# A change to a kernel

A Trainium2 kernel in raw Bass. Each change is traced through the code before it is run; then its result is given, and at the end why.

## The inputs

From the reference program:

~~~python
D_MODEL = 1024
BATCH = 1
SEQ = 512
DEPTH = 2
GRID_W = 64
CTX_LEN = 256
NORM_EPS = 1e-6
HEAD_DIM = D_MODEL // 16
GLA_HEADS = 4
GLA_DV = HEAD_DIM
GLA_DK = HEAD_DIM // 2
GLA_GATE_RANK = 16
GLA_TAU = 16.0
GLA_CHUNK = 64
NAT_HEADS = 4
NAT_DH = HEAD_DIM
NAT_WIN_R = 8
NAT_WIN_C = 16
DIFF_HEADS = 4
DIFF_DH = HEAD_DIM
Q_BLOCK = 128
ROPE_BASE = 10000.0
PEER_HEADS = 8
PEER_NKEYS = 128
PEER_EXPERTS = PEER_NKEYS * PEER_NKEYS
PEER_QDIM = 128
PEER_HALF = PEER_QDIM // 2
PEER_TOPK = 16
PEER_TOKEN_BLOCK = 128
GLA_WIDTH = GLA_HEADS * GLA_DV
NAT_WIDTH = NAT_HEADS * NAT_DH
DIFF_WIDTH = DIFF_HEADS * 2 * DIFF_DH
MIX_WIDTH = GLA_WIDTH + NAT_WIDTH + DIFF_WIDTH
PROJ_SIZES = (GLA_HEADS * GLA_DK, GLA_HEADS * GLA_DK, GLA_WIDTH, GLA_WIDTH, GLA_GATE_RANK, GLA_GATE_RANK,
              NAT_WIDTH, NAT_WIDTH, NAT_WIDTH, DIFF_WIDTH, DIFF_WIDTH, DIFF_WIDTH)
PROJ_WIDTH = sum(PROJ_SIZES)
kernel_name = "hybrid_gla_natten_diffattn_peer_dit"
def setup_inputs(seed: int = 0) -> dict:
    key = jax.random.key(seed)
    ks = jax.random.split(key, 21)
    D = D_MODEL
    def nrm(k, shape, s):
        return jax.random.normal(k, shape, jnp.float32) * s
    return {
        "x": nrm(ks[0], (BATCH, SEQ, D), 1.0),
        "c": nrm(ks[1], (BATCH, D), 1.0),
        "ctx": nrm(ks[2], (BATCH, CTX_LEN, D), 1.0),
        "c_ctx": nrm(ks[3], (D,), 1.0),
        "ada_w": nrm(ks[4], (DEPTH, D, 6 * D), 0.5 * D ** -0.5),
        "ada_b": nrm(ks[5], (DEPTH, 6 * D), 0.01),
        "norm1_g": 1.0 + nrm(ks[6], (DEPTH, D), 0.02),
        "norm2_g": 1.0 + nrm(ks[7], (DEPTH, D), 0.02),
        "w_in": nrm(ks[8], (DEPTH, D, PROJ_WIDTH), D ** -0.5),
        "gla_gate_up": nrm(ks[9], (DEPTH, 2, GLA_GATE_RANK, GLA_HEADS * GLA_DK), GLA_GATE_RANK ** -0.5),
        "gla_gate_b": 1.0 + nrm(ks[10], (DEPTH, 2, GLA_HEADS * GLA_DK), 0.1),
        "gla_norm_g": 1.0 + nrm(ks[11], (DEPTH, GLA_WIDTH), 0.02),
        "nat_rpb": nrm(ks[12], (DEPTH, NAT_HEADS, 2 * NAT_WIN_R - 1, 2 * NAT_WIN_C - 1), 0.1),
        "diff_lambda": nrm(ks[13], (DEPTH, 4, DIFF_DH), 0.1),
        "diff_norm_g": 1.0 + nrm(ks[14], (DEPTH, DIFF_WIDTH), 0.02),
        "w_out": nrm(ks[15], (DEPTH, MIX_WIDTH, D), MIX_WIDTH ** -0.5),
        "peer_wq": nrm(ks[16], (DEPTH, D, PEER_HEADS * PEER_QDIM), D ** -0.5),
        "peer_subkeys": nrm(ks[17], (DEPTH, 2, PEER_NKEYS, PEER_HALF), PEER_HALF ** -0.5),
        "peer_u": nrm(ks[18], (DEPTH, PEER_EXPERTS, D), D ** -0.5),
        "peer_v": nrm(ks[19], (DEPTH, PEER_EXPERTS, D), PEER_HEADS ** -0.5),
        "final_g": 1.0 + nrm(ks[20], (D,), 0.02),
    }
def setup_inputs(seed=0):
    import zlib
    import numpy as np
    out = dict(_drawn_inputs(seed))
    spreads = {}
    factors = {'ada_b': 3.184,
     'norm1_g': 5.821,
     'norm2_g': 15.387,
     'gla_gate_b': 5.074,
     'gla_norm_g': 8.0,
     'nat_rpb': 8.0,
     'diff_lambda': 5.866,
     'diff_norm_g': 37.867,
     'final_g': 8.747}
    for name, (base, spread) in spreads.items():
        noise = np.random.default_rng([zlib.crc32(name.encode()), seed]).standard_normal(out[name].shape)
        drawn = base * np.exp(spread * noise) if base else spread * noise
        out[name] = jnp.asarray(drawn.astype(out[name].dtype))
    for name, factor in factors.items():
        out[name] = (out[name] * factor).astype(out[name].dtype)
    return out
~~~

## The kernel

This version passes the check below. Parts that the changes do not touch are left out, as marked.

~~~python
from contextlib import ExitStack
from math import exp as _exp
import numpy as np
import concourse.bass as bass
from concourse import mybir
ALU = mybir.AluOpType
ACT = mybir.ActivationFunctionType
F32 = mybir.dt.float32
U8 = mybir.dt.uint8
U32 = mybir.dt.uint32
AX_X = mybir.AxisListType.X
P = 128
# ... lines 13 to 31 left out
LEVEL_GROUPS = [LEVELS[0:4], LEVELS[4:7]]
# ... lines 33 to 46 left out
def shape_constants():
# ... lines 48 to 64 left out
    return {
        "rope": rope.reshape(SEQ, 128), "levels": levels.reshape(P, len(LEVELS) * P),
        "small": np.concatenate([np.eye(P, dtype=np.float32), block, window, iota], axis=1),
# ... lines 68 to 107 left out
class Chain:
    def __init__(self, eng, sem):
        self.eng, self.sem, self.count = eng, sem, 0
    def mark(self, ins):
        self.count += 1
        ins.then_inc(self.sem, 1)
        return self.count
# ... lines 115 to 137 left out
def setup(nc, m, PR, HT, first_w, scratch):
    with Stage(nc, "setup") as st:
# ... lines 140 to 148 left out
        tr = st.ps("tr", [P, 512])
# ... lines 150 to 156 left out
        with nc.Block() as block:
            @block.sync
            def _(sp):
# ... lines 160 to 162 left out
                sp.dma_start(m.small[:, :], m.c_small).then_inc(consts, 16)
# ... lines 164 to 197 left out
            def _(pe):
                pe.wait_ge(silu_ready, 1)
                pe.wait_ge(consts, 16)
                nc.tensor.transpose(tr[:, 0:2 * KD], silu_rows[:], m.small[0:2 * KD, 0:2 * KD]).then_inc(silu_tr, 1)
# ... lines 202 to 217 left out
            def _(dve):
# ... lines 219 to 222 left out
                nc.vector.tensor_copy(m.silu[:].rearrange("p s k -> p (s k)"), tr[:, 0:2 * KD]).then_inc(silu_col, 1)
                dve.wait_ge(consts, 16)
                for strip in range(4):
                    for stream in range(2):
                        one = m.small[32 * strip:32 * strip + 2, 32 * strip + 1 - stream:32 * strip + 2 - stream]
# ... lines 228 to 243 left out
def norm_modulate(nc, m, l, gain, which, t0, t1, HT, st, block, ht, rows_of, H=None, after=None, ready=False):
# ... lines 245 to 248 left out
    tr = st.ps("htr", [P, 2, 2, 512])
# ... lines 250 to 265 left out
    def _(act):
# ... lines 267 to 273 left out
        for i, t in enumerate(tiles):
            act.wait_ge(trs, i + 1)
            nc.scalar.activation(HT[:, 0:4, t * P:(t + 1) * P], tr[:, i % 2, 0].rearrange("p (k n) -> p k n", n=P),
                                 ACT.Copy).then_inc(ev0, 1)
    @block.vector
    def _(dve):
# ... lines 280 to 293 left out
        def evacuate(i):
            t = tiles[i]
            dve.wait_ge(trs, i + 1)
            nc.vector.tensor_copy(HT[:, 4:8, t * P:(t + 1) * P],
                                  tr[:, i % 2, 1].rearrange("p (k n) -> p k n", n=P)).then_inc(ev1, 1)
# ... lines 299 to 323 left out
    def _(pe):
        for i, t in enumerate(tiles):
# ... lines 326 to 329 left out
            for k in range(KD):
                mm = nc.tensor.transpose(tr[:, i % 2, k // 4, (k % 4) * P:(k % 4 + 1) * P],
                                         h[:, i % 2 if own else t, k * P:(k + 1) * P], m.ident)
# ... lines 333 to 518 left out
def build(nc, a, out, stop=None, keep=None):
# ... lines 520 to 523 left out
    m.c_small, m.c_rope, m.c_levels = a["small"], a["rope"], a["levels"]
# ... lines 525 to 527 left out
    with ExitStack() as ctx:
# ... lines 529 to 532 left out
        m.X = sb("X", [P, NT, D])
        m.silu = sb("silu", [P, 2, KD])
        m.ssq = sb("ssq", [P, NT])
        m.first_stat = sb("firststat", [P, 3, NT])
        m.rstat = sb("rstat", [P, 4, NT * HEADS])
        m.small = sb("small", [P, SMALL])
        m.pad = sb("rpbpad", [DEPTH * HEADS * 15, P])
        m.rpb_in = ctx.enter_context(nc.semaphore("rpb_in"))
        m.ident = m.small[:, 0:P]
        m.block = m.small[:, P:P + 256]
        m.window = m.small[:, P + 256:P + 256 + GRID_W]
        m.iota = m.small[:, P + 256 + GRID_W:SMALL]
        m.ug = [ctx.enter_context(nc.semaphore(f"u_rows{i}")) for i in range(RING)]
        m.hg = [ctx.enter_context(nc.semaphore(f"head_rows{i}")) for i in range(HEAD_RING - RING)]
        m.vg = [ctx.enter_context(nc.semaphore(f"v_rows{i}")) for i in range(RING)]
        m.first_w = [ctx.enter_context(nc.semaphore(f"first_w{i}")) for i in range(PROJ_RING[0])]
        m.kept_in = [ctx.enter_context(nc.semaphore(f"kept{i}")) for i in range(len(KEPT_COLUMNS))]
        for l in range(DEPTH):
            layer(nc, m, l, stop, out)
            if stop is not None:
                return
def layer(nc, m, l, stop, out):
    t0 = CT if l == DEPTH - 1 else 0
    with nc.sbuf_tensor(f"Y{l}", [P, NT, D], F32) as Y:
        with nc.sbuf_tensor(f"PR{l}", [P, NT, PROJ], F32) as PR:
            with nc.sbuf_tensor(f"HT{l}", [P, KD, TOK], F32) as HT, nc.sbuf_tensor(f"W{l}", [P, PROJ_RING[l], KD, 512], F32) as w:
                if l == 0:
                    setup(nc, m, PR, HT, w, Y)
                project(nc, m, l, HT, PR, w, Y)
                if stop == "proj":
                    return
            gla(nc, m, l, PR, Y)
            if stop == "gla":
                return
            neighbourhood(nc, m, l, PR, Y)
            if stop == "nat":
                return
            differential(nc, m, l, PR, Y)
            if stop == "diff":
                return
        experts(nc, m, l, t0, Y, out)
def bcast(ap, at, n):
    dims = [list(x) for x in ap.ap]
    return bass.AP(ap.tensor, ap.offset, dims[:at] + [[0, n]] + dims[at:])
def stretch(ap, n):
    dims = [list(x) for x in ap.ap]
    assert dims[-1][1] == 1
    return bass.AP(ap.tensor, ap.offset, dims[:-1] + [[0, n]])
# ... lines 581 to 586 stand in the diff
    tiles = list(range(t0, NT))
    T = len(tiles)
    items = [(n, g) for n in range(T) for g in range(2)]
    BUFS = 3
    copies_by = [sum(len(LEVEL_GROUPS[g]) for _, g in items[:i]) for i in range(len(items) + 1)]
    head_rows = [slice(32 * h, 32 * h + 32) for h in range(HEADS)]
    steps = [(d, n) for n in range(NT - 1) for d in range(2)]
    turns = [[(0, n) for n in range(4)], [(1, n) for n in range(4)], [(0, 4), (1, 4)]]
    with Stage(nc, f"gla{l}") as st:
        KQ = st.sb("KQ", [P, 2, TOK])
        B = st.sb("B", [P, 2, NT, P + 1])
        QW = st.sb("QW", [P, 2, TOK])
        S = st.sb("S", [P, 2, NT, 256])
        up, brow, bcol = st.sb("up", [32, 2, P]), st.sb("brow", [2, P]), st.sb("bcol", [P, 2])
        GT = st.sb("GT", [32, TOK])
        a, e, g = st.sb("a", [P, 2, TOK]), st.sb("e", [P, 2, TOK]), st.sb("g", [P, 2, TOK])
        run_on, tot = st.sb("runon", [P, NT, P + 1]), st.sb("tot", [P, 2, NT])
        KN = st.sb("KN", [P, 2, NT - 1, P])
        warm = st.sb("warm", [P, 1])
        masks = st.sb("masks", [P, len(LEVELS), P], U8)
        F = st.sb("F", [P, BUFS, 2, 4, P])
        logs = F[:, 1:3].rearrange("p b x n i -> p (b x n i)")[:, 0:2 * NT * (P + 1)].rearrange("p (d t s) -> p d t s", d=2, t=NT)
        Q = st.sb("Q", [P, 2, HEADS, P])
        A = st.sb("A", [P, 2, HEADS, P])
        banks = st.ps("banks", [P, 8, 512])
        Z = banks[:, 0:4].rearrange("p (d b) n -> p d (b n)", d=2)
        sc, own, O = banks[:, 0:4], banks[:, 4:6], banks[:, 6:8]
        small, blank, cleared, zeroed, loaded, reset = (st.sem(x) for x in (
            "small", "blank", "cleared", "zeroed", "loaded", "reset"))
        btr, bready, gtrs, gts, ktrs, qtrs, evk, evq = (st.sem(x) for x in (
            "btr", "bready", "gtrs", "gts", "ktrs", "qtrs", "evk", "evq"))
        zs, absz, lows, expz, lns, chain, scans, args = (st.sem(x) for x in (
            "zs", "absz", "lows", "expz", "lns", "chain", "scans", "args"))
        exits, tots, entries, kw, qw, kwtr, kn, upd, us = (st.sem(x) for x in (
            "exits", "tots", "entries", "kw", "qw", "kwtr", "kn", "upd", "us"))
        subs, absd, decays, tables, scs, cps, own_q, owns, own_copied, outs, ev = (st.sem(x) for x in (
            "subs", "absd", "decays", "tables", "scores", "copies", "ownq", "owns", "owncopied", "outs", "ev"))
        first_subs, turned_nat, nat_ev = st.sem("firstsubs"), st.sem("turnednat"), st.sem("natev")
        def nat_bank(c):
            return banks[:, 2 * c:2 * c + 2].rearrange("p b n -> p (b n)")
        def differences(eng, i, last):
            n, grp = items[i]
            t = tiles[n]
            for lv, s in enumerate(LEVEL_GROUPS[grp]):
                for d in range(2):
                    b = B[:, d, t, 1 - d:P + 1 - d].rearrange("p (n a s) -> p n a s", a=2, s=s)
                    border = b[:, :, 0:1, s - 1:s] if d == 0 else b[:, :, 1:2, 0:1]
                    ins = eng.tensor_tensor(halves(F[:, i % BUFS, d, lv], s, 4 * P * (1 - 2 * d)), b,
                                            stretch(bcast(border[:, :, 0], 2, 2), s), ALU.subtract)
            ins.then_inc(last, 1)
        with nc.Block() as block:
            @block.sync
            def _(sp):
                sp.dma_start(brow[:], m.a["gla_gate_b"][l]).then_inc(small, 16)
                sp.wait_ge(blank, 1)
                for d in range(2):
                    sp.dma_start(up[16 * d:16 * d + 16, d], m.a["gla_gate_up"][l, d]).then_inc(small, 16)
# ... lines 644 to 659 left out
            def _(pe):
                def keys_and_queries(first, last):
                    for x, (c0, sem, done) in enumerate(((GK, ktrs, evk), (GQ, qtrs, evq))):
                        if first:
                            pe.wait_ge(done, 1)
                        for t in range(first, last):
                            mm = nc.tensor.transpose(banks[:, 6 + x, (t - first) * P:(t - first + 1) * P], PR[:, t, c0:c0 + P], m.ident)
                        mm.then_inc(sem, 1)
                for half in range(2):
                    for t in range(4 * half, min(4 * half + 4, NT)):
                        mm = nc.tensor.transpose(banks[0:32, 4 + half, (t % 4) * P:(t % 4 + 1) * P], PR[:, t, GG:GG + 32], m.ident)
                    mm.then_inc(gtrs, 1)
                keys_and_queries(0, 4)
                pe.wait_ge(small, 48)
                nc.tensor.transpose(banks[:, 2, 0:2], brow[:], m.small[0:2, 0:2]).then_inc(btr, 1)
                pe.wait_ge(gts, 2)
                for d in range(2):
                    if d:
                        pe.wait_ge(bready, 1)
                    nc.tensor.matmul(Z[:, d, 0:512], up[:, d], GT[:, 0:512], start=True, stop=True)
                    nc.tensor.matmul(Z[:, d, 512:TOK], up[:, d], GT[:, 512:TOK], start=True, stop=True).then_inc(zs, 1)
                keys_and_queries(4, NT)
                if l:
                    pe.wait_ge(m.kept_in[1], 16 * AHEAD)
                for x, c0 in enumerate((NK, NQ)):
                    for c in range(2):
                        if x == 0:
                            pe.wait_ge(lows, c + 1)
                        else:
                            pe.wait_ge(nat_ev, c + 1)
                        for t in range(t0 if x else 0, NT):
                            mm = nc.tensor.transpose(nat_bank(c)[:, t * P:(t + 1) * P], PR[:, t, c0 + c * P:c0 + (c + 1) * P], m.ident)
                        mm.then_inc(turned_nat, 1)
                def own_scores(n):
                    t = tiles[n]
                    pe.wait_ge(own_q, n + 1)
                    if n >= 2:
                        pe.wait_ge(own_copied, n - 1)
                    nc.tensor.matmul(own[:, n % 2], KQ[:, 0, t * P:(t + 1) * P], Q[:, n % 2].rearrange("p h i -> p (h i)"),
                                     start=True, stop=True).then_inc(owns, 1)
                def scores(i):
                    pe.wait_ge(tables, i + 1)
                    if i:
                        pe.wait_ge(cps, copies_by[i])
                    else:
                        pe.wait_ge(nat_ev, 4)
                    for lv in range(len(LEVEL_GROUPS[items[i][1]])):
                        for h, rows in enumerate(head_rows):
                            mm = nc.tensor.matmul(sc[:, h, lv * P:(lv + 1) * P], F[rows, i % BUFS, 0, lv], F[rows, i % BUFS, 1, lv],
                                                  start=True, stop=True)
                    mm.then_inc(scs, 1)
                def output(n):
                    t = tiles[n]
                    pe.wait_ge(cps, copies_by[2 * n + 2])
                    if n >= 2:
                        pe.wait_ge(ev, n - 1)
                    for d in range(2):
                        nc.tensor.matmul(O[:, n % 2, 0:256], QW[:, d, t * P:(t + 1) * P], S[:, d, orders[d].index(t)],
                                         start=d == 0, stop=False, skip_group_check=True)
                    for h in range(HEADS):
                        mm = nc.tensor.matmul(O[:, n % 2, 64 * h:64 * h + 64], A[:, n % 2, h], PR[:, t, GV + 64 * h:GV + 64 * h + 64],
                                              start=False, stop=h == HEADS - 1, skip_group_check=True)
                    mm.then_inc(outs, 1)
                own_scores(0)
                scores(0)
                for b, turn in enumerate(turns):
                    if b == 0:
                        pe.wait_ge(evk, 2)
                        pe.wait_ge(evq, 2)
                    if b == 2:
                        pe.wait_ge(kn, 1)
                    for i, (d, n) in enumerate(turn):
                        t = orders[d][n]
                        pe.wait_ge(kw, d + 1)
                        src = (g if d == 0 else e)[:, d, t * P:(t + 1) * P]
                        mm = nc.tensor.transpose(banks[:, 6 + b % 2, i * P:(i + 1) * P], src, m.ident)
                    mm.then_inc(kwtr, 1)
                own_scores(1)
                scores(1)
                scores(2)
                own_scores(2)
                pe.wait_ge(cleared, 2)
                for i, (d, n) in enumerate(steps):
                    t = orders[d][n]
                    if i >= 2:
                        pe.wait_ge(us, i - 1)
                    for h, rows in enumerate(head_rows):
                        mm = nc.tensor.matmul(banks[rows, 6 + i % 2, 64 * h:64 * h + 64], KN[:, d, n, rows],
                                              PR[:, t, GV + 64 * h:GV + 64 * h + 64], start=True, stop=True)
                    mm.then_inc(upd, 1)
                scores(3)
                pe.wait_ge(us, len(steps))
                pe.wait_ge(qw, 2)
                for i, (n, grp) in enumerate(items):
                    if i >= 3 and i + 1 < len(items):
                        scores(i + 1)
# ... lines 756 to 761 stand in the diff
                def keys(first, last):
                    act.wait_ge(ktrs, 1 + (first > 0))
                    nc.scalar.activation(KQ[:, 0, first * P:last * P], banks[:, 6, 0:(last - first) * P], ACT.Copy).then_inc(evk, 1)
                def turned(b):
                    act.wait_ge(kwtr, b + 1)
                    src = banks[:, 6 + b % 2, 0:len(turns[b]) * P].rearrange("p (n i) -> p n i", i=P)
                    into = KN[:, b, 0:4] if b < 2 else KN[:, :, 4]
                    nc.scalar.activation(into, src, ACT.Copy).then_inc(kn, 1)
                nc.scalar.activation(warm[:], m.ident[:, 0:1], ACT.Exp)
                keys(0, 4)
                act.wait_ge(bready, 1)
                for d in range(2):
                    act.wait_ge(zs, d + 1)
                    nc.scalar.activation(a[:, d], Z[:, d, 0:TOK], ACT.Abs, bias=bcol[:, d:d + 1]).then_inc(absz, 1)
                keys(4, NT)
                for d in range(2):
                    act.wait_ge(absz, d + 1)
                    nc.scalar.activation(e[:, d], a[:, d], ACT.Exp, scale=-1.0).then_inc(expz, 1)
                for d in range(2):
                    act.wait_ge(expz, d + 1)
                    nc.scalar.activation(e[:, d], e[:, d], ACT.Ln, bias=1.0).then_inc(lns, 1)
                def by_tile(x):
                    return x.rearrange("p (t s) -> p t s", s=P)
                def decay(i):
                    f = F[:, i % BUFS, :, 0:len(LEVEL_GROUPS[items[i][1]])]
                    if i == 0:
                        act.wait_ge(first_subs, 1)
                    else:
                        act.wait_ge(subs, i)
                    nc.scalar.activation(f, f, ACT.Abs).then_inc(absd, 1)
                    act.wait_ge(absd, i + 1)
                    nc.scalar.activation(f, f, ACT.Exp, scale=-1.0 / TAU).then_inc(decays, 1)
                def own_queries(n):
                    t = tiles[n]
                    if n == 0:
                        act.wait_ge(zeroed, 1)
                        act.wait_ge(evq, 2)
                    if n >= 2:
                        act.wait_ge(owns, n - 1)
                    for h, rows in enumerate(head_rows):
                        ins = nc.scalar.activation(Q[rows, n % 2, h], KQ[rows, 1, t * P:(t + 1) * P], ACT.Copy, scale=2.0)
                    ins.then_inc(own_q, 1)
                def copy_own(n):
                    act.wait_ge(owns, n + 1)
                    if n >= 2:
                        act.wait_ge(outs, n - 1)
                    nc.scalar.activation(A[:, n % 2].rearrange("p h i -> p (h i)"), own[:, n % 2], ACT.Copy).then_inc(own_copied, 1)
                def evacuate(n):
                    act.wait_ge(outs, n + 1)
                    nc.scalar.activation(Y[:, tiles[n], 0:256], O[:, n % 2, 0:256], ACT.Copy).then_inc(ev, 1)
# ... lines 812 to 849 left out
            def _(dve):
                link = Chain(dve, chain)
                def queries(first, last):
                    dve.wait_ge(qtrs, 1 + (first > 0))
                    nc.vector.tensor_scalar(KQ[:, 1, first * P:last * P], banks[:, 7, 0:(last - first) * P], 32 ** -0.5, None,
                                            ALU.mult).then_inc(evq, 1)
                for half in range(2):
                    cols = slice(512 * half, min(512 * half + 512, TOK))
                    dve.wait_ge(gtrs, half + 1)
                    nc.vector.tensor_copy(GT[:, cols], banks[0:32, 4 + half, 0:cols.stop - cols.start]).then_inc(gts, 1)
                dve.wait_ge(btr, 1)
                nc.vector.tensor_copy(bcol[:], banks[:, 2, 0:2]).then_inc(bready, 1)
# ... lines 862 to 887 left out
                def table(i):
                    n, grp = items[i]
                    t = tiles[n]
                    count = len(LEVEL_GROUPS[grp])
                    f = F[:, i % BUFS, :, 0:count]
                    dve.wait_ge(decays, i + 1)
                    nc.vector.tensor_tensor(f, f, bcast(KQ[:, :, t * P:(t + 1) * P], 2, count), ALU.mult).then_inc(tables, 1)
                def state(i):
# ... lines 896 to 901 left out
                    nc.vector.scalar_tensor_tensor(out=S[:, d, n + 1], in0=S[:, d, n], scalar=tot[:, d, orders[d][n]:orders[d][n] + 1],
                                                   in1=banks[:, 6 + i % 2, 0:256], op0=ALU.mult, op1=ALU.add).then_inc(us, 1)
                def copies(i):
# ... lines 905 to 908 left out
                    for lv in range(len(LEVEL_GROUPS[grp])):
                        if lv or grp:
                            dve.wait_ge(cps, copies_by[i] + lv)
                        nc.vector.copy_predicated(A[:, n % 2], bcast(masks[:, 4 * grp + lv], 1, HEADS), sc[:, :, lv * P:(lv + 1) * P]).then_inc(cps, 1)
# ... lines 913 to 930 left out
                for b in range(2):
                    nc.vector.memset(banks[:, 6 + b, 0:256], 0.0).then_inc(cleared, 1)
# ... lines 933 to 942 left out
def neighbourhood(nc, m, l, PR, Y):
# ... lines 944 to 946 left out
    N = 2 * len(pairs)
# ... lines 948 to 953 left out
    with Stage(nc, f"nat{l}") as st:
# ... lines 955 to 961 left out
        banks = st.ps("banks", [P, 8, 512])
        flat = banks[:].rearrange("p b n -> p (b n)")
        S = flat[:, 0:2048].rearrange("p (j n) -> p j n", j=2)
        tr, O = flat[:, 2048:3072], banks[:, 6:8]
# ... lines 966 to 968 left out
        rotary, pchain = st.sem("rotary"), st.sem("pchain")
        biases = [st.sem(f"biases{h}") for h in range(HEADS)]
        with nc.Block() as block:
            @block.sync
            def _(sp):
                for h in range(HEADS):
                    sp.dma_start(bias[:, h].rearrange("p r c -> p (r c)"), m.bias[l, h]).then_inc(biases[h], 16)
                sp.dma_start(rope[:], m.c_rope.rearrange("(t p) c -> p t c", p=P)).then_inc(rotary, 16)
                sp.dma_start(g_gain[:], row_bcast(m.a["gla_norm_g"][l])).then_inc(g_gains, 16)
            @block.gpsimd
            def _(pool):
                link = Chain(pool, pchain)
                pool.wait_ge(rotary, 16)
                for t in range(CT, NT):
                    cos = bcast(rope[:, t - CT, 0:64], 1, 8)
                    sin = rope[:, t - CT, 64:128].rearrange("p (a h f) -> p a h f", a=2, h=2)
                    for c0 in (DQ, DK):
                        x = PR[:, t, c0:c0 + 512]
                        xm = x.rearrange("p (g f) -> p g f", f=64)
                        nc.gpsimd.tensor_tensor(r1[:].rearrange("p (g f) -> p g f", f=64), xm, cos, ALU.mult)
                        for half in range(2):
                            src = x.rearrange("p (g a h f) -> p g a h f", g=8, a=2, h=2)[:, :, :, 1 - half]
                            dst = r2[:].rearrange("p (g a h f) -> p g a h f", g=8, a=2, h=2)[:, :, :, half]
                            ins = nc.gpsimd.tensor_tensor(dst, src, bcast(sin[:, :, half], 1, 8), ALU.mult)
                        link(ins)
                        link(nc.gpsimd.tensor_tensor(x, r1[:], r2[:], ALU.add))
            @block.tensor
            def _(pe):
                def score(p):
                    t, c = pairs[p]
                    pieces = ((0, 512), (512, TOK)) if wide[p] else ((0, CTX),)
                    for a, b in pieces:
                        for j in range(2):
                            if p and a == 0:
                                pe.wait_ge(exps, 2 * p - 1 + j)
                            rows = slice(64 * j, 64 * j + 64)
                            mm = nc.tensor.matmul(S[:, j, a:b].rearrange("p (t n) -> p t n", n=P), Y[rows, t, 768 + c * P:768 + (c + 1) * P],
                                                  Y[rows, a // P:b // P, 512 + c * P:512 + (c + 1) * P], start=True, stop=True)
                    mm.then_inc(scores, 1)
                def output(u):
                    p, j = u // 2, u % 2
                    h = 2 * pairs[p][1] + j
                    pe.wait_ge(eva, u + 1)
                    if j == 0 and p >= 2:
                        pe.wait_ge(oev, p - 1)
                    nk = keys[p] // P
                    for k in range(nk):
                        mm = nc.tensor.matmul(O[:, p % 2, 64 * j:64 * j + 64], AT[:, j, k * P:(k + 1) * P],
# ... lines 1017 to 1027 stand in the diff
                        mm = nc.tensor.transpose(tr[:, k * P:(k + 1) * P], E[:, u % 4, k * P:(k + 1) * P], m.ident)
# ... lines 1029 to 1034 stand in the diff
                def exponentials(u):
                    p, j = u // 2, u % 2
                    r = u % STATS
                    if u >= 4:
                        act.wait_ge(trs, u - 3)
                    act.wait_ge(negs, u + 1)
                    nc.scalar.activation(E[:, u % 4, 0:keys[p]], S[:, j, 0:keys[p]], ACT.Exp, bias=stat[:, r, 1:2], scale=-1.0,
                                         accum_out=stat[:, r, 2:3]).then_inc(exps, 1)
                def evacuate(u):
                    p = u // 2
                    act.wait_ge(trs, u + 1)
                    if u >= 2:
                        act.wait_ge(outs, u - 1)
                    nc.scalar.activation(AT[:, u % 2, 0:keys[p]], tr[:, 0:keys[p]], ACT.Copy).then_inc(eva, 1)
                exponentials(0)
                exponentials(1)
                for p in range(len(pairs)):
                    evacuate(2 * p)
                    if p + 1 < len(pairs):
                        exponentials(2 * p + 2)
                        exponentials(2 * p + 3)
                    evacuate(2 * p + 1)
                    if p == SILU_AT:
                        nc.scalar.activation(g_silu[:, tq:NT], PR[:, tq:NT, GR:GR + 256], ACT.Silu).then_inc(g_silus, 1)
                    if p == ROOT_AT:
                        act.wait_ge(g_mean, 1)
                        nc.scalar.activation(g_stat[:, 2, 0:n_out * HEADS], g_stat[:, 1, 0:n_out * HEADS], ACT.Sqrt).then_inc(g_root, 1)
            @block.vector
            def _(dve):
                def minima(p):
                    t, c = pairs[p]
                    r = 2 * p % STATS
                    dve.wait_ge(scores, p + 1)
                    if not wide[p]:
                        nc.vector.tensor_reduce(stat[:, r:r + 2, 1:2], S[:, :, 0:CTX], AX_X, ALU.min).then_inc(negs, 2)
                        return
                    nc.vector.tensor_reduce(stat[:, r:r + 2, 0:1], S[:, :, 0:CTX], AX_X, ALU.min).then_inc(lows, 1)
                    dve.wait_ge(lows, sum(wide[:p + 1]))
                    first = 6 - 2 * (t - CT)
                    for j in range(2):
                        h = 2 * c + j
                        if sum(wide[:p]) < 2:
                            dve.wait_ge(biases[h], 16)
                        own = S[:, j, CTX:TOK]
                        nc.vector.tensor_tensor_reduce(out=own, in0=own, in1=bias[:, h, first:first + 8].rearrange("p r c -> p (r c)"),
                                                       scale=1.0, scalar=stat[:, r + j, 0:1], op0=ALU.add, op1=ALU.min,
                                                       accum_out=stat[:, r + j, 1:2]).then_inc(negs, 1)
                def invert(p):
# ... lines 1083 to 1085 left out
                def final(p):
# ... lines 1087 to 1090 left out
                    nc.vector.tensor_tensor(Y[:, t, 256 + c * P:256 + (c + 1) * P].rearrange("p (j v) -> p j v", j=2),
                                            O[:, p % 2, 0:P].rearrange("p (j v) -> p j v", j=2),
# ... lines 1093 to 1124 left out
                    if p in G_STEPS:
                        gla_output(G_STEPS.index(p))
                final(len(pairs) - 1)
def differential(nc, m, l, PR, Y):
    maps = 2
    last = l == DEPTH - 1
    CQ = 4
    q0, k0, v0 = DQ, DK, DV
    dv = 128
    y0 = 512
    tq = CT if last else 0
    units = [(t, h) for t in range(tq, NT) for h in range(HEADS)]
    keys = [TOK if t >= CT else CTX for t, _ in units]
    wide = [int(n == TOK) for n in keys]
    N = len(units)
    STATS = 6
    with Stage(nc, f"diff{l}") as st:
        QT, KT = st.sb("QT", [P, CQ, TOK]), st.sb("KT", [P, CQ, TOK])
        E = st.sb("E", [P, 2, maps, TOK])
        AT = st.sb("AT", [P, 2, TOK])
        stat = st.sb("stat", [P, STATS, 16])
        S = st.ps("S", [P, 2, 1024])
        tr = st.ps("tr", [P, 2, 512])
        O = st.ps("O", [P, 2, 512])
        names = ("prep", "evq", "evk", "scores", "negs", "exps", "sums", "chain", "probs", "trs", "eva", "evb", "outs",
                 "oev")
        prep, evq, evk, scores, negs, exps, sums, chain, probs, trs, eva, evb, outs, oev = (st.sem(x) for x in names)
        loads = st.sem("loads")
        lam = st.sb("lam", [P, 4, 64])
        lamv = st.sb("lamv", [P, 8])
        rstat = m.rstat
        sq = st.sb("sq", [P, P])
        lams, lexp = st.sem("lams"), st.sem("lexp")
        with nc.Block() as block:
            @block.sync
            def _(sp):
                sp.dma_start(lam[:].rearrange("p a b -> p (a b)"), row_bcast(
                    m.a["diff_lambda"][l:l + 1].rearrange("l a b -> l (a b)")[0])).then_inc(loads, 16)
            @block.tensor
            def _(pe):
                if l:
                    pe.wait_ge(m.kept_in[2], 16 * AHEAD)
                for t in range(NT):
                    if t >= 2:
                        pe.wait_ge(evq, t - 1)
                        pe.wait_ge(evk, t - 1)
                    for c in range(CQ):
                        mm = nc.tensor.transpose(S[:, t % 2, 512 + c * P:512 + (c + 1) * P], PR[:, t, k0 + c * P:k0 + (c + 1) * P], m.ident)
# ... lines 1173 to 1178 stand in the diff
                    t, c = units[u]
                    pieces = ((0, 512), (512, TOK)) if wide[u] else ((0, CTX),)
                    for a, b in pieces:
                        for j in range(2):
                            if u and a == 0:
                                pe.wait_ge(exps, 2 * u - 1 + j)
                            rows = slice(64 * j, 64 * j + 64)
                            mm = nc.tensor.matmul(S[:, j, a:b], QT[rows, c, t * P:(t + 1) * P], KT[rows, c, a:b], start=True, stop=True)
                            if b == pieces[-1][1]:
                                mm.then_inc(scores, 1)
                def output(u):
                    t, h = units[u]
                    pe.wait_ge(eva, u + 1)
                    if wide[u]:
                        pe.wait_ge(evb, sum(wide[:u + 1]))
                    if u >= 2:
                        pe.wait_ge(oev, u - 1)
                    nk = keys[u] // P
                    for c in range(nk):
                        mm = nc.tensor.matmul(O[:, u % 2, 0:dv], AT[:, u % 2, c * P:(c + 1) * P],
# ... lines 1199 to 1204 stand in the diff
                    pe.wait_ge(probs, u + 1)
                    if u:
                        pe.wait_ge(eva, u)
                        if sum(wide[:u]):
                            pe.wait_ge(evb, sum(wide[:u]))
                    for c in range(keys[u] // P):
                        mm = nc.tensor.transpose(tr[:, c // 4, (c % 4) * P:(c % 4 + 1) * P], E[:, u % 2, 0, c * P:(c + 1) * P], m.ident)
                    mm.then_inc(trs, 1)
                    if u:
                        output(u - 1)
                output(N - 1)
            @block.scalar
            def _(act):
                for t in range(NT):
                    act.wait_ge(prep, t + 1)
                    if t < tq:
                        act.nop().then_inc(evq, 1)
                        continue
                    nc.scalar.activation(QT[:, :, t * P:(t + 1) * P], S[:, t % 2, 0:CQ * P].rearrange("p (c n) -> p c n", n=P),
                                         ACT.Copy, scale=64 ** -0.5).then_inc(evq, 1)
                act.wait_ge(lams, 1)
                nc.scalar.activation(lamv[:, 2:4], lamv[:, 0:2], ACT.Exp).then_inc(lexp, 1)
                def exponentials(u):
                    t, h = units[u]
                    s, r, nk = u % 2, u % STATS, keys[u]
                    if u >= 2:
                        act.wait_ge(trs, u - 1)
                    for j in range(maps):
                        g = maps * u + j
                        act.wait_ge(negs, g + 1)
                        neg = stat[:, r, j:j + 1]
                        nc.scalar.activation(E[:, s, j, 0:nk], S[:, g % 2, 0:nk], ACT.Exp, bias=neg,
                                             accum_out=stat[:, r, 4 + j:5 + j]).then_inc(exps, 1)
                def final(u):
                    t, h = units[u]
                    act.wait_ge(outs, u + 1)
                    factor = stat[:, u % STATS, 8:9]
                    nc.scalar.activation(Y[:, t, y0 + h * dv:y0 + (h + 1) * dv], O[:, u % 2, 0:dv], ACT.Copy, scale=factor)
                    if u:
                        act.wait_ge(oev, u)
                    at = (t - tq) * HEADS + h
                    nc.scalar.activation(sq[:, 0:dv], O[:, u % 2, 0:dv], ACT.Square, scale=factor,
                                         accum_out=rstat[:, 0, at:at + 1]).then_inc(oev, 1)
                exponentials(0)
                for u in range(N):
                    if u + 1 < N:
                        exponentials(u + 1)
                    act.wait_ge(trs, u + 1)
# ... lines 1253 to 1255 left out
                    nc.scalar.activation(AT[:, u % 2, 0:n], tr[:, 0, 0:n], ACT.Copy).then_inc(eva, 1)
                    if u >= 2:
                        final(u - 2)
                final(N - 2)
                final(N - 1)
            @block.vector
            def _(dve):
# ... lines 1263 to 1293 left out
                for u in range(N):
                    combine(u)
                    if u + 1 < N:
                        maxima(u + 1)
                    if wide[u]:
# ... lines 1299 to 1301 left out
                        nc.vector.tensor_copy(AT[:, u % 2, 512:TOK], tr[:, 1, 0:256]).then_inc(evb, 1)
# ... lines 1303 to 1360 left out
def shift_scores(nc, s, sems, first=0, count=PH):
    heads, top = slice(first * TOPK, (first + count) * TOPK), s.top[:, first:first + count]
    nc.vector.tensor_tensor(s.soft[:, heads].rearrange("p (h k) -> p h k", k=TOPK), top, stretch(top[:, :, 0:1], TOPK),
                            ALU.subtract).then_inc(sems.shifted, 1)
def split_places(nc, link, s, first, count):
    heads = slice(first * TOPK, (first + count) * TOPK)
    pos = s.pos[:, first:first + count].rearrange("p h k -> p (h k)")
# ... lines 1368 to 1379 left out
    nc.vector.tensor_copy(s.idxf[:, :, first:first + count], s.idx[:, :, first:first + count])
# ... lines 1381 to 1413 left out
        both = s.chosen[:, first // HH]
# ... lines 1415 to 1424 left out
def soften(nc, dve, link, s, sems, n, place, first=0, count=PH):
    dve.wait_ge(sems.soft, n + 1)
    heads, sums = slice(first * TOPK, (first + count) * TOPK), s.sums[:, :, first:first + count]
# ... lines 1428 to 1450 left out
def softmax_exp(nc, act, s, sems, n, first=0, count=PH):
    heads = slice(first * TOPK, (first + count) * TOPK)
# ... lines 1453 to 1459 left out
def experts(nc, m, l, t0, Y, out):
    tiles = list(range(NT - HIDDEN, NT)) + list(range(CT, NT - HIDDEN)) + list(range(t0, CT))
    T = len(tiles)
# ... lines 1463 to 1483 left out
    with Stage(nc, f"experts{l}") as st:
# ... lines 1485 to 1515 left out
        tr, mod = pair[:, 0], pair[:, 1]
# ... lines 1517 to 1570 left out
        def query_banks(i):
            return [tr, mod] if i == 0 else [mod, mod]
# ... lines 1573 to 1589 left out
        home, turn_of, before, last_in = [], [], [], {}
# ... lines 1591 to 1607 left out
        with nc.Block() as block:
            @block.gpsimd
            def _(pool):
# ... lines 1611 to 1626 left out
                for q, (j, first, count) in enumerate(segs):
                    for k in range(count):
# ... lines 1629 to 1636 left out
                    for e in range(count):
# ... lines 1638 to 1642 left out
                for e in range(SLOTS - PLACES, SLOTS):
                    _, done, count = place_of(v_number(len(segs) - 1, e))
                    pool.wait_ge(done, count)
# ... lines 1646 to 1685 left out
            def _(act):
# ... lines 1687 to 1699 left out
                def queries(i, banks=(0, 1)):
                    for b in banks:
# ... lines 1702 to 1781 left out
                def spread_weights(q):
                    j, first, count = segs[q]
# ... lines 1784 to 1786 left out
                    slots = slice(first, first + count)
# ... lines 1788 to 1790 left out
                    if count == HALF:
                        act.wait_ge(zeroed, 1)
                        for h in range(2):
                            at = s.pairs[HALF * h:HALF * h + HALF]
                            into = bass.AP(at.tensor, at.offset + 16 * h, [[RING * D, HALF], [16 * 32, GROUP], [33, 16]])
                            ins = nc.scalar.activation(into, tr[HALF * h:HALF * h + HALF, P:2 * P].rearrange(
                                "p (c h g) -> p c h g", c=GROUP, h=2)[:, :, h], ACT.Copy)
                    else:
                        act.wait_ge(zeroed, 2)
                        for c in range(GROUP):
                            into = bass.AP(s.spread.tensor, s.spread.offset + c * 32 * 32, [[RING * D, P], [33, 32]])
                            ins = nc.scalar.activation(into, tr[:, P + 32 * c:P + 32 * c + 32], ACT.Copy)
# ... lines 1803 to 1842 left out
            def _(pe):
                def transposes(kind, i):
# ... lines 1845 to 1850 left out
                    for k in range(KD):
                        if kind == "y" and k == KD // 2:
                            pe.wait_ge(normed, i + 1)
                        mm = nc.tensor.transpose(turn[:, k // 4, (k % 4) * P:(k % 4 + 1) * P],
                                                 Y[:, tiles[i], k * P:(k + 1) * P], m.ident)
# ... lines 1856 to 1868 left out
                def late_transposes(i):
# ... lines 1870 to 1874 left out
                    for k in range(KD):
                        mm = nc.tensor.transpose(pair[:, k // 4, (k % 4) * P:(k % 4 + 1) * P],
                                                 Y[:, tiles[i], k * P:(k + 1) * P], m.ident)
                    mm.then_inc(late_turns, 1)
                def queries(i, banks=(0, 1)):
# ... lines 1880 to 1884 left out
                    for b, bank in enumerate(query_banks(i)):
                        if b not in banks:
# ... lines 1887 to 1891 left out
                        for c in range(4):
                            h = 4 * b + c
                            for k in range(KD):
                                mm = nc.tensor.matmul(bank[:, c * P:(c + 1) * P], wq[:, k, h * P:(h + 1) * P],
# ... lines 1896 to 1910 left out
                def turn_experts(q):
# ... lines 1912 to 1914 left out
                    nc.tensor.transpose(tr[:, 0:P], s.chosen[:, q if q < 2 else segs[q][0] % 2], m.ident).then_inc(etr, 1)
                transposes("y", 0)
                pe.wait_ge(key_in, 16)
                nc.tensor.transpose(ps[:, 0, 0:NKEYS], s.cand[:, 0:NKEYS], m.ident).then_inc(ytrs, 1)
# ... lines 1919 to 1943 left out
                def next_turn(i):
# ... lines 1945 to 1951 left out
                    for k in range(KD):
                        mm = nc.tensor.transpose(ps[:, k // 4, (k % 4) * P:(k % 4 + 1) * P], next_h[:, k * P:(k + 1) * P], m.ident)
# ... lines 1954 to 2002 left out
                def turn_weights(q):
# ... lines 2004 to 2007 left out
                    nc.tensor.transpose(tr[:, P:2 * P], s.w[:], m.ident).then_inc(wtr, 1)
                def weighted_sum(q, g):
                    j, first, count = segs[q]
# ... lines 2011 to 2019 left out
                    placed = s.pairs if count == HALF else s.spread
                    for half in range(2):
                        for c in range(GROUP):
                            e = column(q, g * GROUP + c)
                            mm = nc.tensor.matmul(acc[32 * c:32 * c + 32, 0, half], placed[:, e * 32:e * 32 + 32],
                                                  place_of(v_number(q, g * GROUP + c))[0][:, 512 * half:512 * half + 512],
                                                  start=g == 0 and first == 0, stop=g == count // GROUP - 1 and first + count == SLOTS)
                    mm.then_inc(sums, 1)
                for q, (j, first, count) in enumerate(segs):
# ... lines 2029 to 2033 left out
                    for g in range(count // GROUP):
# ... lines 2035 to 2037 left out
            def _(dve):
# ... lines 2039 to 2122 left out
                def turn_ids(q):
                    dve.wait_ge(etr, q + 1)
                    if segs[q][2] == SLOTS:
                        nc.vector.tensor_copy(s.turned[:, q % 2], tr[:, 0:P]).then_inc(turned, 1)
                        return
                    for h in range(2):
                        part = slice(HALF * h, HALF * h + HALF)
                        ins = nc.vector.tensor_copy(s.turned[part, q % 2, 0:HALF].rearrange("p (c g) -> p c g", c=GROUP),
                                                    tr[part, 0:P].rearrange("p (c h g) -> p c h g", c=GROUP, h=2)[:, :, h])
# ... lines 2132 to 2144 left out
                def weigh(q):
                    j, first, count = segs[q]
# ... lines 2147 to 2150 left out
                    gate, gelu = s.gate[:, j % 2, first:first + count], s.gelu[:, first:first + count]
                    if count == SLOTS:
# ... lines 2153 to 2184 left out
                for q, (j, first, count) in enumerate(segs):
                    adding = add_out(j - 1) if j else iter(())
                    for k in range(count):
# ... lines 2188 to 2244 left out
~~~

## The check

Each version is built for the chip and then run in the instruction-level simulator with its race detector on. The run must end, and the outputs must be finite and agree with the reference within bounds. A version can fail by a data race, a semaphore race, a deadlock, NaN or inf, wrong values, a read of memory that it has not written, or a refusal by the build. The simulator fills memory that was never written with NaN and refuses most reads of bytes that still belong to an earlier tile.

## Change 1, to the kernel above

~~~diff
--- before.py
+++ after.py
@@ -581,6 +581,9 @@
 def halves(ap, s, apart):
     (step, count), (one, n) = [list(x) for x in ap.ap]
     return bass.AP(ap.tensor, ap.offset, [[step, count], [2 * s, n // (2 * s)], [s + apart, 2], [one, s]])
+def unread(nc, m, bank, count):
+    for _ in range(count):
+        nc.tensor.matmul(bank, m.ident, m.small[:, 0:256], start=True, stop=True)
 def gla(nc, m, l, PR, Y):
     t0 = CT if l == DEPTH - 1 else 0
     orders = [[0, 1, 2, 3, 4, 5], [1, 0, 5, 4, 3, 2]]
@@ -756,6 +759,8 @@
                     if n >= 2 and grp == 0 and n + 1 < T:
                         own_scores(n + 1)
                     if grp == 1:
+                        if n >= T - 2:
+                            unread(nc, m, banks[:, 7, 0:256], 2)
                         output(n)
             @block.scalar
             def _(act):
@@ -1017,11 +1022,16 @@
                                               PR[:, k, NV + h * 64:NV + (h + 1) * 64], start=k == 0, stop=k == nk - 1)
                     mm.then_inc(outs, 1)
                 score(0)
+                unread(nc, m, O[:, 1, 0:256], 4)
                 for u in range(N):
                     p, j = u // 2, u % 2
                     if j == 0 and p + 1 < len(pairs):
                         score(p + 1)
+                    if u == 0:
+                        unread(nc, m, O[:, 1, 0:256], 2)
                     pe.wait_ge(exps, u + 1)
+                    if u >= N - 2:
+                        unread(nc, m, banks[:, 0, 0:256], 2)
                     if u:
                         pe.wait_ge(eva, u)
                     for k in range(keys[p] // P):
@@ -1029,6 +1039,7 @@
                     mm.then_inc(trs, 1)
                     if u:
                         output(u - 1)
+                unread(nc, m, banks[:, 0, 0:256], 2)
                 output(N - 1)
             @block.scalar
             def _(act):
@@ -1173,6 +1184,7 @@
                     for c in range(CQ if t >= tq else 0):
                         mm = nc.tensor.transpose(S[:, t % 2, c * P:(c + 1) * P], PR[:, t, q0 + c * P:q0 + (c + 1) * P], m.ident)
                     mm.then_inc(prep, 1)
+                    unread(nc, m, tr[:, 1, 0:256], 1)
                 pe.wait_ge(evq, NT)
                 pe.wait_ge(evk, NT)
                 def score(u):
@@ -1199,6 +1211,7 @@
                                               PR[:, c, v0 + h * dv:v0 + (h + 1) * dv], start=c == 0, stop=c == nk - 1)
                     mm.then_inc(outs, 1)
                 score(0)
+                unread(nc, m, tr[:, 1, 0:256], 3)
                 for u, (t, h) in enumerate(units):
                     if u + 1 < N:
                         score(u + 1)
~~~

### Trace

Step 1. The diff in order.
- `unread` is a new helper: `count` fp32 matmuls of `m.ident` against `m.small[:, 0:256]` into a given PSUM region, with no semaphore and no wait.
- gla: two such matmuls into `banks[:, 7, 0:256]` before `output(n)`, for n >= T-2.
- neighbourhood, start: four into `O[:, 1, 0:256]` (bank 7) after `score(0)`, two more at u == 0.
- neighbourhood, end: two into `banks[:, 0, 0:256]` at u >= N-2 after the `exps` wait, and two before `output(N - 1)`.
- differential: one into `tr[:, 1, 0:256]` per prep tile, then three after `score(0)`.

Step 2. The helper's operands. `m.ident` is `m.small[:, 0:P]`, so lhsT is [128,128]. The moving operand is [128,256], identity plus half of `m.block`, and the output is [128,256] fp32, 1 KiB in one 2 KiB bank. `m.small` is filled by the setup DMA and PE passed `pe.wait_ge(consts, 16)` there, so the bytes exist and are finite. TensorE reads SBUF and writes PSUM, so every operand is legal. The signature matches the calls, and `m`, `banks`, `O` and `tr` are in scope at each.

Step 3. Side effects. `start=True` clears written bits over the whole bank in the written quadrants, per the Trainium skill's PSUM page. An accumulation group left open in the target bank would be damaged. In gla the previous group in bank 7 ended with `stop=h == HEADS - 1` before the new code, and `output(n)` later starts with `start=d == 0`. No group is cut. What remains is who still reads the old data.

Step 4. Differential. S, tr and O are separate allocations. `tr[:, 1]` first gets transposes at u = 0, after `score(0)` on the same PE queue, and PE writes land in issue order. Its printed reader is DVE's copy `tr[:, 1, 0:256]` into AT. That copy's wait is left out; trs is incremented only after the u = 0 transposes have overwritten columns 0:256, when the tile is wide. For l = 0 and a narrow tile, no column of `tr[:, 1]` is read. PE writes six junk matmuls in prep and three afterwards, all before the first trs. This hunk is quiet on the printed lines.

Step 5. Neighbourhood, first part. `S` is banks 0-3, `tr` 4-5, `O` 6-7. The six junk matmuls on bank 7 come before any output of p = 1, whose first is `output(2)`, issued at u = 3. `output(0)` writes bank 6. `final(1)` reads bank 7 only after that. The `start=k == 0` writes at p = 1, one for each j, replace the junk in the columns 0:P that `final(1)` reads. No reader exists in between.

Step 6. Neighbourhood, end. Bank 0 is `S[:, 0, 0:512]`. At u = N-2 PE has passed `pe.wait_ge(exps, N-1)`, so `exponentials(N-2)`, the last reader of S with j = 0, has finished. Could DVE still read bank 0? `minima` of the last pair reads it in the reduce and, when wide, in the `tensor_tensor_reduce`; the exponential waited `negs` >= N-1, which follows both for j = 0. `exponentials(N-1)` reads `S[:, 1]`, banks 2 and 3. The last `score` was issued at u = N-4, so nothing later uses bank 0. `exps` closes this one.

Step 7. gla, shapes. The views give `O = banks[:, 6:8]`, so `O[:, n % 2]` is bank 6 for even n and bank 7 for odd n. `KEYS` and TOK give NT = 6 and CT = 2; for l = 0 T = 6, for l = 1 T = 4, and both are even. The guard fires at n = 4, 5 and at n = 2, 3.

Step 8. gla, n = 4, l = 0. Bank 7 then holds `output(3)`, issued at i = 7. Its reader is ACT's `evacuate(3)`: `act.wait_ge(outs, n + 1)` with outs >= 4, then a Copy of `O[:, 1, 0:256]` into Y, then ev becomes 4. Which wait puts the junk after that read? The `ev` wait lies inside `output(n)`, after the new call, and asks at n = 4 for ev >= 3 only, meaning `evacuate(2)`. So even that wait, if it came first, would not cover bank 7.

Step 9. Indirect edges for the same trip. Between `output(3)` and the junk PE runs:
- i = 8: `scores(9)` waits tables >= 10 and cps >= copies_by[9]; `own_scores(5)` waits own_q >= 6 and own_copied >= 4.
- i = 9: `scores(10)` waits tables >= 11 and cps >= copies_by[10].

tables 11 needs decays 11, so `decay(10)` on ACT. That needs subs 10 and F slot 10 % 3 = 1, last used by item 7, whose scores PE issued at i = 6, before `output(3)`. So `decay(10)` need not follow `outs` 4. own_copied 4 is `copy_own(3)`, which waits outs >= 2. The copies of n = 4 consume `copy_own(4)`, which waits outs >= 3. own_q 6 is `own_queries(5)`, waiting owns >= 4. None of these requires outs >= 4, so none is forced behind `evacuate(3)`.

Step 10. Could ACT's own queue supply the edge? ACT is strict FIFO, so if `evacuate(3)` sits before `decay(10)` or `copy_own(4)` in the ACT program, the increment of the later one covers the read. Lines 812 to 849, which hold that order, are left out. The printed waits allow either placement; evacuation is double buffered (`ev, n - 1`), so it may legally trail.

Step 11. The n = 5 trip. Bank 7 is the bank about to be written, and its old reader is again `evacuate(3)`. `output(5)` has the right wait, `pe.wait_ge(ev, 4)`, but the junk precedes it. By then `scores(11)` has waited on copies(10), hence likely `copy_own(5)`, which waits outs >= 4, but again its place relative to `evacuate(3)` is unseen. For l = 1 the same holds at n = 2 with `evacuate(1)`: `output(2)` asks ev >= 1, while bank 7 needs ev >= 2.

Step 12. Consequence if unordered: a PE write and an ACT read of the same bank and quadrants, a collision by the PSUM page, and Y might receive junk. No wait is added anywhere, so no deadlock and no new semaphore meeting arises.

Step 13. Weighing. Neighbourhood and differential close on `exps` and PE order. The gla hunk writes bank 7 ahead of the only printed wait that guards it, and at n = T-2 that wait is one evacuation short. Only an unseen ACT order could close it. The forecast is a data race in gla, PE's junk against `evacuate(T-3)`; a pass would need ACT to evacuate before the later decay or copy that PE waits for.

Verdict before the run: it fails with a data race (chance of passing: 36 in 100).

### Result

The version failed with a data race.

~~~text
PsumBankConflict: PSUM bank conflict (core 0): PE WRITE(gla0_banks) and the earlier Activation READ(gla0_banks) both use PSUM bank 7, partitions 0-31, and nothing orders them: the earlier instruction is Activation instruction #175 and engine PE is only synchronized with Activation instructions through #171.
Prior Instruction I-2041 : ACT Activation wait:S[gla0_outs]>=4 out=[dt.float32@Y0_set+3072:[[6144, 128], [1, 256]]] in=[dt.float32@gla0_banks_set+3584:[[4096, 128], [1, 256]], 0, 1, 0] func=ActivationFunctionType.Copy  update:S[gla0_ev]++1
Current Instruction I-1863 :  PE Matmult out=[dt.float32@gla0_banks_set+3584:[[4096, 128], [1, 256]]] in=[dt.float32@small_set:[[464, 128], [1, 256]], dt.float32@small_set:[[464, 128], [1, 128]]] start_tensor_calc=True stop_tensor_calc=True tile_size=(128, 128) tile_position=(0, 0) 
~~~

## Trying a fix

Steps 7 and 8 found it. In `gla0`, offset 3584 is 7 × 512, bank 7. Activation #175 waits `outs` for 4, so it is `evacuate(3)`, while PE is covered through #171 only. The added call at n = 4 supplies no `ev` wait. With the calls kept on bank 7 and in this place, a repair must count `evacuate(T - 3)`, so `ev` must reach T - 2, before both trips. A wait there keeps the chosen bank and place.

~~~diff
--- before.py
+++ after.py
@@ -761,4 +761,5 @@
                     if grp == 1:
                         if n >= T - 2:
+                            pe.wait_ge(ev, T - 2)
                             unread(nc, m, banks[:, 7, 0:256], 2)
                         output(n)
~~~

With T = 6 the wait asks for `ev` 4, after `evacuate(3)`; with T = 4 it asks for 2, after `evacuate(1)`. Bank 7 gets no newer output before n = T - 1, so one value serves both trips. `output(T - 3)` is already issued, so a deadlock would need left-out ACT work ahead of that evacuation to wait for PE work behind the new wait, which is unlikely. A hidden fault in the later stages is the remaining risk. Chance of passing: 87 in 100.

The patched version passed the check.

The run confirms that `ev` at T - 2 before the calls removes the conflict and brings no deadlock; the patched version was not run on a chip. This cures the fault. It gives up an overlap: `output(T - 2)` now also waits for `evacuate(T - 3)`, which its own bank does not need. Aiming the calls at `O[:, n % 2]` after `output`'s own `ev` wait would avoid that. The tries put the conflict "at n = 4"; the message names no trip, so that is likely only.

## Why change 1 failed

The rule is the check's demand for an order between two engines on one PSUM bank. The Trainium skill's PSUM page gives the chip's side: TensorE writing a bank and quadrant while ScalarE reads it raises an error and can spoil the read. Before the change, `output(n)` passed `pe.wait_ge(ev, n - 1)` ahead of its first write, and that count covers the previous reader of its own bank.

The trace in hindsight. Step 8 decided it: the call fixed on bank 7 lands while `evacuate(T - 3)` may still read, and the `ev` wait that comes later asks for one evacuation less. Step 9 found no printed edge that forces the read first, and its counts recompute: item 7's scores at i = 6, `own_copied` >= 4, `copy_own(3)` needing `outs` >= 2.

Step 7 says "`KEYS` and TOK give NT = 6"; `KEYS` is no printed name, and six follows from the six entries in each list of `orders`.

Step 4 says that `tr[:, 1]` "first gets transposes at u = 0". That holds for l = 1 only. For l = 0 the units of tiles 0 and 1 are narrow and fill only `tr[:, 0]`, so `tr[:, 1]` gets its first transposes at u = 8, still behind the added matmuls on the PE queue.

Step 10 rested on left-out lines for ACT's order. The message settles it: the Copy comes after the last Activation instruction that PE was synchronized with. The message names `gla0`, so step 11's l = 1 trip was not reported; in the patched version the same wait covers that trip too. The neighbourhood and differential additions stayed in the patched version, so the closings in steps 4 to 6 agree with that run.

To carry over. When extra matmuls write a PSUM bank of a double-buffered output, find which earlier iteration's result that bank holds and check that a wait already passed on PE covers that result's evacuation; a fixed bank index can fall on the other buffer, one evacuation beyond what the loop's own wait asks.
